# A change to a kernel

A Trainium2 kernel in raw Bass for eight cores. Each change is traced through the code before it is run; then its result is given, and at the end why.

## The inputs

From the reference program:

~~~python
D_MODEL = 1024
BATCH = 8
SEQ = 4096
DEPTH = 1
HEAD_DIM = 64
A_HEADS = D_MODEL // (2 * HEAD_DIM)
A_KV_HEADS = max(1, A_HEADS // 4)
A_WINDOW = 128
B_HEADS = D_MODEL // (2 * HEAD_DIM)
B_PATTERNS = ((128, 1), (512, 4), (2048, 16))
BLOCK = 128
ROPE_THETA = 10000.0
EPS = 1e-6
NEG = -1e30
A_WIDTH = A_HEADS * HEAD_DIM
A_KV_WIDTH = A_KV_HEADS * HEAD_DIM
B_WIDTH = B_HEADS * HEAD_DIM
MIX_WIDTH = A_WIDTH + B_WIDTH
IN_SPLITS = (A_WIDTH, A_KV_WIDTH, A_KV_WIDTH, A_WIDTH, B_WIDTH, B_WIDTH, B_WIDTH, B_WIDTH)
IN_WIDTH = sum(IN_SPLITS)
def setup_inputs(seed: int = 0) -> dict:
    key = jax.random.key(seed)
    ks = jax.random.split(key, 10)
    f32 = jnp.float32
    x = jax.random.normal(ks[0], (BATCH, SEQ, D_MODEL), f32)
    norm_gain = 1.0 + 0.1 * jax.random.normal(ks[1], (DEPTH, D_MODEL), f32)
    w_in = jax.random.normal(ks[2], (DEPTH, D_MODEL, IN_WIDTH), f32) * D_MODEL ** -0.5
    q_norm_a = 1.0 + 0.1 * jax.random.normal(ks[3], (DEPTH, HEAD_DIM), f32)
    k_norm_a = 1.0 + 0.1 * jax.random.normal(ks[4], (DEPTH, HEAD_DIM), f32)
    sinks_a = 0.5 * jax.random.normal(ks[5], (DEPTH, A_HEADS), f32)
    q_norm_b = 1.0 + 0.1 * jax.random.normal(ks[6], (DEPTH, HEAD_DIM), f32)
    k_norm_b = 1.0 + 0.1 * jax.random.normal(ks[7], (DEPTH, HEAD_DIM), f32)
    w_out = jax.random.normal(ks[8], (DEPTH, MIX_WIDTH, D_MODEL), f32) * MIX_WIDTH ** -0.5
    return {"x": x, "norm_gain": norm_gain, "w_in": w_in,
            "q_norm_a": q_norm_a, "k_norm_a": k_norm_a, "sinks_a": sinks_a,
            "q_norm_b": q_norm_b, "k_norm_b": k_norm_b, "w_out": w_out}
~~~

## The kernel

This version passes the check below. Parts that the changes do not touch are left out, as marked.

~~~python
import math
import numpy as np
import ml_dtypes
import concourse.bass as bass
import concourse.mybir as mybir
from collections import namedtuple
from contextlib import ExitStack
from concourse.bass_utils import run_bass_kernel_spmd
F32 = mybir.dt.float32
BF16 = mybir.dt.bfloat16
AF = mybir.ActivationFunctionType
ALU = mybir.AluOpType
S = 4096
D = 1024
E_IN = 3328
NCORES = 8
EPS = 1e-6
TB = 512
NTB = S // TB
NR, NA, NJJ = 4, 4, 32
C_QA, C_KA, C_VA, C_GA, C_QB, C_KB, C_VB, C_GB = 0, 512, 640, 768, 1280, 1792, 2304, 2816
QA, QB, KB = ([(_c + 128 * _i, _g, _k, _t + _i) for _i in range(4)]
              for _c, _g, _k, _t in ((C_QA, 0, "q", 0), (C_QB, 2, "q", 4), (C_KB, 3, "k", 1)))
QK = [(C_KA, 1, "k", 0), QA[0], QA[1], KB[0], QA[2], QA[3], KB[1], QB[0], QB[1], KB[2], QB[2], KB[3], QB[3]]
NQK = len(QK)
# ... lines 26 to 30 left out
def make_groups():
    groups = []
    add = lambda n, kind, *which: groups.extend((n, kind, i) for i in which)
    add(0, "qk", 0, 1, 2)
    add(1, "turn", 0, 1, 2, 3)
    add(1, "qk", 0, 1, 2)
    for pair in ((3, 6), (4, 5)):
        for n in range(2):
            add(n, "qk", *pair)
    for n in range(2):
        add(n, "gate", 0, 1)
    add(0, "qk", 7, 8)
    add(1, "qk", 7, 8)
    for n in range(2):
        add(n, "gate", 2, 3)
    for i in range(2):
        add(i, "va", 0)
        add(0, "vb", 2 * i)
        add(0, "qk", 9 + i)
        add(0, "vb", 2 * i + 1)
        add(1, "qk", 9 + i)
    for n in range(2):
        add(n, "gate", 4, 5)
    for i in range(2):
        add(1, "vb", 2 * i)
        add(0, "qk", 11 + i)
        add(1, "vb", 2 * i + 1)
        add(1, "qk", 11 + i)
    for n in range(2):
        add(n, "gate", 6, 7)
    for n in range(2, NTB):
        for i in range(NQK):
            add(n, "qk", i)
# ... lines 64 to 70 left out
GROUPS = make_groups()
NG = len(GROUPS)
of_kind = lambda kind: [(_n, _i) for _n, _kind, _i in GROUPS if _kind == kind]
CHUNKS, VTILES, GATES = of_kind("qk"), of_kind("vb"), of_kind("gate")
CHAIN, VTILE, GATED = ({_x: _k for _k, _x in enumerate(_list)} for _list in (CHUNKS, VTILES, GATES))
TURNED = {_i: _g for _g, (_n, _kind, _i) in enumerate(GROUPS) if _kind == "turn"}
GEND = [1 + max(_g for _g in range(NG) if GROUPS[_g][0] == _n) for _n in range(NTB)]
FIRST_CHUNK = [0, 0] + [_n * NQK for _n in range(2, NTB)]
LAST_GATES = [(0, 6)] + [(_n, 4) for _n in range(2, NTB)]
LAST_CHUNKS = [2 * NQK - 1] + [(_n + 1) * NQK - 1 for _n in range(2, NTB)]
def chunks_beside(lag, all_gates):
    beside, left = [], []
    for n, kind, i in GROUPS:
        now = []
        if kind == "qk":
            left.append(CHAIN[n, i])
            now = left[:-lag]
        elif kind == "gate" and (all_gates or (n, i) in LAST_GATES):
            now = left
        left = left[len(now):]
        beside.append(now)
    return beside
def build_nc():
    nc = bass.Bass("TRN2", target_bir_lowering=False)
    dt = lambda name, shape, dtype, kind: nc.dram_tensor(name, shape, dtype, kind=kind).ap()
    x = dt("x", [S, D], F32, "ExternalInput")
    w_in = dt("w_in", [D, E_IN], F32, "ExternalInput")
    w_out = dt("w_out", [D, D], F32, "ExternalInput")
    gain_b = dt("gain_b", [128, D], F32, "ExternalInput")
    gvec = dt("gvec", [128, 4], F32, "ExternalInput")
    sinks_rep = dt("sinks_rep", [128, 4], F32, "ExternalInput")
    cosT = dt("cosT", [128, S], F32, "ExternalInput")
# ... lines 103 to 109 stand in the diff
    KTs = dt("KTs", [5, 128, S], BF16, "Internal")
    GTs = dt("GTs", [8, 128, S], BF16, "Internal")
    VAs = dt("VAs", [S, 128], BF16, "Internal")
    VBs = dt("VBs", [S, 4, 128], BF16, "Internal")
    MTs = dt("MTs", [8, 128, S // 2], BF16, "Internal")
    with ExitStack() as ctx:
        sem = lambda n: ctx.enter_context(nc.semaphore(n))
        sems = lambda n, k: [sem(f"{n}{i}") for i in range(k)]
        sb = lambda n, s, d: ctx.enter_context(nc.sbuf_tensor(n, s, d))
        early = dict(Qc0=sb("Qc0", [128, S // NWIN], BF16), Kc0=sb("Kc0", [128, S], BF16),
                     Gc0=sb("Gc0", [128, S // NWIN], BF16), V1_0=sb("V1_0", [128, 17, 128], BF16),
                     mask_a=sb("mask_a", [128, 2, 512], BF16), ones_sb=sb("ones_sb", [128, 64], BF16),
                     sinkb=sb("sinkb", [128, 4], F32))
        with ExitStack() as c1:
            PB = projection_buffers(nc, c1)
        AB = attention_buffers(nc, ctx, early)
        OB = output_buffers(nc, ctx)
# ... lines 127 to 133 stand in the diff
        def tensor(e):
            P["tensor"](e)
            A["tensor"](e)
            O["tensor"](e)
        def scalar(e):
            P["scalar"](e)
            A["scalar"](e)
            O["scalar"](e)
        def vector(e):
            P["vector"](e)
            A["vector"](e)
            O["vector"](e)
        def gpsimd(e):
            P["gpsimd"](e)
            A["gpsimd"](e)
        def sync(e):
            P["sync"](e, lambda: A["sync"](e, True))
            A["sync"](e, False)
            O["sync"](e)
        with nc.Block() as block:
            block.tensor(tensor)
            block.scalar(scalar)
            block.vector(vector)
# ... lines 157 to 179 stand in the diff
        kp16=[sb(f"kp16_{i}", [128, TB], BF16) for i in range(NKP)],
# ... lines 181 to 200 stand in the diff
    s_tr, s_x0, s_x1v, s_x1s = sem("s_tr"), sem("s_x0"), sem("s_x1v"), sem("s_x1s")
    is_q = lambda k: QK[CHUNKS[k][1]][2] == "q"
    position = lambda n, i: CHAIN[n, i] - FIRST_CHUNK[n]
    qs_of_slot = lambda k: sum(is_q(x) for x in range(k % NSO, k + 1, NSO))
    ks_upto = lambda k: sum(not is_q(x) for x in range(k + 1))
    def wait_o16_free(e, k):
        if k >= NSO:
            if is_q(k - NSO):
                e.wait_ge(d_o16[k % NSO], 16 * qs_of_slot(k - NSO))
            else:
                e.wait_ge(s_kp, ks_upto(k - NSO))
    def wait_pj_free(e, g):
        if g < NPJ:
            return
        n, kind, i = GROUPS[g - NPJ]
        if kind == "qk":
            e.wait_ge(s_ta, CHAIN[n, i] + 1)
        elif kind == "vb":
            e.wait_ge(s_vb, VTILE[n, i] + 1)
        elif kind == "va":
            e.wait_ge(s_va, n + 1)
        elif kind == "turn":
# ... lines 223 to 228 stand in the diff
        if n == 0:
            e.wait_ge(s_x0, 4)
        elif n == 1:
            e.wait_ge(s_x1v, 2)
            e.wait_ge(s_x1s, 2)
        else:
            wait_turned(e, n)
    def wait_turned(e, n):
        e.wait_ge(d_xsT[n % NXB], 64 * len(range(n, 1, -NXB)))
    def load_x_tile(e, k):
        xv = T["x"].rearrange("(n j a r) d -> n r a j d", j=NJJ, a=NA, r=NR)
        for a in range(NA):
            e.dma_start(out=xt[k % NXT][32 * a:32 * a + 32, :], in_=xv[k // 4][k % 4][a]).then_inc(d_xt[k % NXT], 16)
    def stored(e, n):
        for s in range(NSO):
            e.wait_ge(d_o16[s], 16 * sum(is_q(k) for k in range(s, n * NQK, NSO)))
        for s in range(NKP):
            e.wait_ge(d_kp[s], 16 * len(range(s, ks_upto(n * NQK - 1), NKP)))
        for s in range(NSG):
            e.wait_ge(d_g16[s], 16 * len(range(s, n * 8, NSG)))
        for s in range(NVS):
            e.wait_ge(d_vst[s], 16 * len(range(s, n * 4, NVS)))
        for s in range(2):
            e.wait_ge(d_vast[s], 16 * len(range(s, n, 2)))
    def tensor(e):
        def project_fm(n, g, col):
            wait_pj_free(e, g)
            wait_xsT(e, n)
            if n == 0:
                e.wait_ge(d_w[wblock(col)], 16)
            for dc in range(8):
# ... lines 260 to 274 stand in the diff
                e.wait_ge(d_w[wblock(C_VB)], 16)
                e.wait_ge(d_w[wblock(C_VB + 256)], 16)
            for dc in range(8):
                i = e.matmul(pj(g)[:], lhsT=xsT[n % NXB][:, dc, j * 128:(j + 1) * 128], rhs=w16[:, dc, C_VB:C_VB + 512],
                             start=(dc == 0), stop=(dc == 7))
            i.then_inc(s_pj, 1)
        def project_va(n, g):
            wait_pj_free(e, g)
            for j in range(4):
                for dc in range(8):
                    i = e.matmul(pj(g)[:, 128 * j:128 * j + 128], lhsT=xsT[n % NXB][:, dc, j * 128:(j + 1) * 128],
                                 rhs=w16[:, dc, C_VA:C_VA + 128], start=(dc == 0), stop=(dc == 7))
            i.then_inc(s_pj, 1)
        def turn_x(g, j):
            wait_pj_free(e, g)
            e.wait_ge(s_xs16, 4 + j + 1)
            for c in range(8):
                i = e.transpose(out=tr_ps[g % NPJ][:, c, :], in_=xs16[j][:, c * 128:(c + 1) * 128], identity=ident_sb[:])
            i.then_inc(s_pj, 1)
        e.wait_ge(d_ident, 16)
        for j in range(4):
            e.wait_ge(s_xs16, j + 1)
            for c in range(8):
                i = e.transpose(out=tr_ps[j][:, c, :], in_=xs16[j][:, c * 128:(c + 1) * 128], identity=ident_sb[:])
            i.then_inc(s_tr, 1)
        for g, (n, kind, i) in enumerate(GROUPS):
            if kind == "qk":
                project_fm(n, g, QK[i][0])
            elif kind == "vb":
                project_vb(n, g, i)
            elif kind == "va":
                project_va(n, g)
            elif kind == "turn":
                turn_x(g, i)
# ... lines 309 to 315 stand in the diff
            if k >= 1:
                e.wait_ge(s_ss, k)
            e.activation(out=junk16[:], in_=xt[k % NXT][:], func=AF.Square, accum_out=ss[:, k:k + 1]).then_inc(s_ss, 1)
        def rms(k0, k1):
            e.wait_ge(s_ss, k1)
            e.activation(out=rstd[:, k0:k1], in_=ss[:, k0:k1], func=AF.Ln, scale=1.0 / D, bias=EPS).then_inc(s_ln, k1 - k0)
            e.wait_ge(s_ln, k1)
            e.activation(out=rstd[:, k0:k1], in_=rstd[:, k0:k1], func=AF.Exp, scale=-0.5).then_inc(s_rs, k1 - k0)
        def square_and_copy(n, g, i):
            k = CHAIN[n, i]
# ... lines 326 to 337 stand in the diff
        def inverse_norm(k):
            cs = k % NCH
            e.wait_ge(s_ms, k + 1)
            if k >= NCH:
                e.wait_ge(s_o16, k - NCH + 1)
            e.activation(out=rinv[cs][:], in_=ms_ps[k % 2][:], func=AF.Ln, bias=EPS).then_inc(s_lnv, 1)
            e.wait_ge(s_lnv, k + 1)
            e.activation(out=rinv[cs][:], in_=rinv[cs][:], func=AF.Exp, scale=-0.5,
                         bias=(-math.log(8.0) if is_q(k) else 0.0)).then_inc(s_rinv, 1)
        def gate(g, x):
            s = x % NSG
            e.wait_ge(s_pj, g + 1)
            if x >= NSG:
                e.wait_ge(d_g16[s], 16 * (x // NSG))
            e.activation(out=g16[s][:], in_=pj(g)[:], func=AF.Silu).then_inc(s_g16, 1)
        def store_gate(x):
            n, gi = GATES[x]
            e.wait_ge(s_g16, x + 1)
            e.dma_start(out=T["GTs"][gi][:, n * TB:(n + 1) * TB], in_=g16[x % NSG][:]).then_inc(d_g16[x % NSG], 16)
        def keep_turned(j):
            e.wait_ge(s_tr, j + 1)
            e.activation(out=xsT[0][:, :, j * 128:(j + 1) * 128], in_=tr_ps[j][:], func=AF.Copy).then_inc(s_x0, 1)
        def keep_second(g, j):
            e.wait_ge(s_pj, g + 1)
            e.activation(out=xsT[1][:, :, j * 128:(j + 1) * 128], in_=tr_ps[g % NPJ][:], func=AF.Copy).then_inc(s_x1s, 1)
        e.dma_start(out=ident_sb[:], in_=T["ident"]).then_inc(d_ident, 16)
        e.dma_start(out=gainb[:], in_=T["gain_b"]).then_inc(d_gain, 16)
# ... lines 365 to 371 left out
        beside = chunks_beside(2, True)
        for g, (n, kind, i) in enumerate(GROUPS):
            if kind == "qk" and i == 0 and 1 < n < NTB - 1:
                rms(4 * (n + 1), 4 * (n + 2))
            for k in beside[g]:
                inverse_norm(k)
            if kind == "qk":
# ... lines 379 to 389 left out
            elif kind == "gate":
# ... lines 391 to 396 left out
                elif 1 < n < NTB - 2 and i >= 4:
                    squares(4 * (n + 2) + i - 4)
        store_gate(len(GATES) - 1)
    def vector(e):
        def scale_x(k):
            e.wait_ge(s_rs, k + 1)
            if k >= 4:
                if k < 8:
                    e.wait_ge(s_tr, k - 3)
                elif k < 12:
                    e.wait_ge(s_pj, TURNED[k - 8] + 1)
# ... lines 408 to 411 left out
            e.scalar_tensor_tensor(out=xs16[k % 4][:], in0=xt[k % NXT][:], scalar=rstd[:, k:k + 1], in1=gainb[:],
                                   op0=ALU.mult, op1=ALU.mult).then_inc(s_xs16, 1)
        def rotate_cos(n, g, i):
            k = CHAIN[n, i]
            cs, gc = k % NCH, QK[i][1]
            e.wait_ge(s_qc, k + 1)
            if i == 0:
                e.wait_ge(d_cs[n % 2], 32 * (n // 2 + 1))
            if k >= NCH:
                e.wait_ge(s_tc, k - NCH + 1)
            e.scalar_tensor_tensor(out=ta[cs][:], in0=pj(g)[:], scalar=gv[:, gc:gc + 1], in1=cosb[n % 2][:],
# ... lines 423 to 432 stand in the diff
            if k >= NCH:
                e.wait_ge(s_o16, k - NCH + 1)
            e.tensor_tensor(out=tc[k % NCH][:], in0=ta[k % NCH][:], in1=tb[k % NCH][:], op=ALU.add).then_inc(s_tc, 1)
        def normalise(k):
# ... lines 437 to 439 left out
            e.tensor_tensor(out=o16[k % NSO][:], in0=tc[k % NCH][:], in1=rinv[k % NCH][:],
                            op=ALU.mult).then_inc(s_o16, 1)
        def copy_vb(n, g, j):
            k = VTILE[n, j]
            e.wait_ge(s_pj, g + 1)
            if k >= NVS:
                e.wait_ge(d_vst[k % NVS], 16 * (k // NVS))
            e.tensor_copy(out=vst[k % NVS][:], in_=pj(g)[:].rearrange("p (m e) -> p m e", m=4)).then_inc(s_vb, 1)
        def copy_va(n, g):
            e.wait_ge(s_pj, g + 1)
            if n >= 2:
                e.wait_ge(d_vast[n % 2], 16 * (n // 2))
            e.tensor_copy(out=vast[n % 2][:], in_=pj(g)[:].rearrange("p (j e) -> p j e", j=4)).then_inc(s_va, 1)
        def keep_turned(j):
            e.wait_ge(s_tr, j + 1)
            e.tensor_copy(out=xsT[0][:, :, j * 128:(j + 1) * 128], in_=tr_ps[j][:]).then_inc(s_x0, 1)
        def keep_second(g, j):
            e.wait_ge(s_pj, g + 1)
            e.tensor_copy(out=xsT[1][:, :, j * 128:(j + 1) * 128], in_=tr_ps[g % NPJ][:]).then_inc(s_x1v, 1)
        scale_x(0)
        scale_x(1)
        keep_turned(0)
# ... lines 462 to 468 stand in the diff
            elif kind == "va":
                copy_va(n, g)
            elif kind == "turn":
# ... lines 472 to 481 stand in the diff
                normalise(k)
            if kind == "qk":
                p = position(n, i)
                if n < 2 and 20 <= p < 24:
                    scale_x(8 + p - 20)
                elif 1 < n < NTB - 1 and i in (1, 3, 5, 7):
# ... lines 488 to 493 stand in the diff
            if x >= NKP:
                e.wait_ge(d_kp[x % NKP], 16 * (x // NKP))
            e.tensor_copy(out=kp16[x % NKP][:].rearrange("p (j a r) -> p r a j", a=NA, r=NR),
                          in_=o16[k % NSO][:].rearrange("p (r a j) -> p r a j", a=NA, r=NR)).then_inc(s_kp, 1)
        for b, c in enumerate(WCOLS):
            if b < 2:
                e.wait_ge(d_xt[b], 64)
            elif b == 2:
                e.wait_ge(d_xt[1], 128)
# ... lines 503 to 510 stand in the diff
        vav = T["VAs"].rearrange("(n j a r) e -> n a j r e", j=NJJ, a=NA, r=NR)
        def load_x(k):
            if k >= NXT:
                e.wait_ge(s_xs16, k - NXT + 1)
            load_x_tile(e, k)
        def load_tables(n):
            if n >= 2:
                e.wait_ge(s_tb, CHAIN[n - 2, NQK - 1] + 1)
            e.dma_start(out=cosb[n % 2][:], in_=T["cosT"][:, n * TB:(n + 1) * TB]).then_inc(d_cs[n % 2], 16)
            e.dma_start(out=sinb[n % 2][:], in_=T["sinT"][:, n * TB:(n + 1) * TB]).then_inc(d_cs[n % 2], 16)
        def store_qk(k):
            n, i = CHUNKS[k]
            cols = slice(n * TB, (n + 1) * TB)
            if is_q(k):
                e.wait_ge(s_o16, k + 1)
                e.dma_start(out=T["QTs"][QK[i][3]][:, cols], in_=o16[k % NSO][:]).then_inc(d_o16[k % NSO], 16)
            else:
                x = ks_upto(k) - 1
                e.wait_ge(s_kp, x + 1)
                e.dma_start(out=T["KTs"][QK[i][3]][:, cols], in_=kp16[x % NKP][:]).then_inc(d_kp[x % NKP], 16)
        def store_vb(n, j):
            k = VTILE[n, j]
            e.wait_ge(s_vb, k + 1)
            e.dma_start(out=vbv[n][j], in_=vst[k % NVS][:]).then_inc(d_vst[k % NVS], 16)
        def store_va(n):
            e.wait_ge(s_va, n + 1)
            e.dma_start(out=vav[n], in_=vast[n % 2][:]).then_inc(d_vast[n % 2], 16)
        def turn_x(k):
            n, j = k // 4, k % 4
            e.wait_ge(s_xs16, k + 1)
            if n >= NXB and j == 0:
                e.wait_ge(s_pj, GEND[n - NXB])
# ... lines 543 to 556 stand in the diff
            for k in beside[g]:
                store_qk(k)
            if kind == "qk":
                p = position(n, i)
                if n < 2 and 12 <= p < 16:
# ... lines 562 to 567 left out
                if 1 < n < NTB - 1 and i in (3, 5, 7, 9):
                    turn_x(4 * (n + 1) + (i - 3) // 2)
                    if n + 2 < NTB:
                        load_x(4 * (n + 2) + (i - 3) // 2)
            elif kind == "vb":
                store_vb(n, i)
            elif kind == "va":
                store_va(n)
            elif kind == "gate" and i == 4 and n == NTB - 2:
                load_first_pair()
    return dict(tensor=tensor, scalar=scalar, vector=vector, gpsimd=gpsimd, sync=sync, stored=stored,
                s_pj=s_pj, s_g16=s_g16, s_lnv=s_lnv, s_tb=s_tb, s_va=s_va)
M_A1, M_B1, M_B4, M_B4F, M_B16, M_B16F = range(6)
NMASK = 6
LAG, NP = 3, 6
NWIN, NU = 2, 16
Job = namedtuple("Job", "u w c dil n r half mask col0 group first last")
Group = namedtuple("Group", "u w c kind n r last fin")
def make_jobs():
    jobs, groups = [], []
    for u in range(NU):
# ... lines 589 to 599 left out
        for kind, n, r, work in plans:
            for i, (dil, jn, jr, half, mask, col0) in enumerate(work):
                jobs.append(Job(u, w, c, dil, jn, jr, half, mask, col0, len(groups), i == 0, i == len(work) - 1))
            fin = sum(g.kind == "tok" for g in groups)
# ... lines 604 to 608 left out
NFIN = sum(g.kind == "tok" for g in GROUPS_OUT)
UEND = [1 + max(k for k, j in enumerate(JOBS) if j.u == u) for u in range(NU)]
FEND = [4 * (u + 1) for u in range(NU)]
KLOAD = [6 * (u // 8) + (u % 8 // 2 if u % 8 < 4 else u % 8 - 2) for u in range(NU)]
# ... lines 613 to 615 left out
NMX = 4
def attention_buffers(nc, ctx, E):
    sb = lambda n, s, d: ctx.enter_context(nc.sbuf_tensor(n, s, d))
    W = S // NWIN
    B = dict(E)
    B["Pb"] = [sb(f"Pb{i}", [128, 2, 512], BF16) for i in range(NP)]
    B["tot"] = [sb(f"tot{i}", [128, 2, TB], F32) for i in range(2)]
    B["Rt"] = [sb(f"Rt{i}", [128, TB], F32) for i in range(2)]
    B["M1"] = [sb(f"M1_{i}", [128, TB], F32) for i in range(2)]
    B["Mx"] = [sb(f"Mx{i}", [128, TB], BF16) for i in range(NMX)]
    B["Qc"] = [E["Qc0"], sb("Qc1", [128, W], BF16)]
    B["Kc"] = [E["Kc0"], sb("Kc1", [128, S], BF16)]
    B["Gc"] = [E["Gc0"], sb("Gc1", [128, W], BF16)]
    B["V1"] = [E["V1_0"], sb("V1_1", [128, 17, 128], BF16)]
    B["V4"] = [sb(f"V4_{i}", [128, 4, 5, 128], BF16) for i in range(2)]
    B["V16"] = [sb(f"V16_{i}", [128, 16, 2, 128], BF16) for i in range(2)]
    B["mask_b"] = sb("mask_b", [128, NMASK - 1, 2, 512], BF16)
    B["acc"] = sb("acc", [128, 2, W], F32)
    B["mixw"] = sb("mixw", [128, 8, W], BF16)
    B["wo16"] = sb("wo16", [128, 8, D], BF16)
    ps = lambda n: ctx.enter_context(nc.psum_tensor(n, [128, 2, 512], F32))
    B["st_ps"] = [ps(f"st_ps{i}") for i in range(2)]
    B["ol_ps"] = [ps(f"ol_ps{i}") for i in range(2)]
    return B
def attend(nc, sem, sems, T, B, P, d_wo):
    W = S // NWIN
    mask_a, mask_b, sinkb, ones_sb, wo16 = B["mask_a"], B["mask_b"], B["sinkb"], B["ones_sb"], B["wo16"]
    Qc, Kc, Gc, V1, V4, V16 = B["Qc"], B["Kc"], B["Gc"], B["V1"], B["V4"], B["V16"]
    Pb, acc, tot, Rt, M1, Mx, mixw, st_ps, ol_ps = (B[n] for n in ("Pb", "acc", "tot", "Rt", "M1", "Mx", "mixw", "st_ps", "ol_ps"))
    d_c2, d_mb = sem("d_c2"), sem("d_mb")
    d_q, d_k, d_g, d_mx = sems("d_q", 2), sems("d_k", 2), sems("d_g", 2), sems("d_mx", NMX)
    d_v1, d_v4, d_v16 = sems("d_v1", 2), sems("d_v4", 2), sems("d_v16", 2)
    s_sink, s_ones = sem("s_sink"), sem("s_ones")
    s_st, s_exp, s_mask, s_pv = sem("s_st"), sem("s_exp"), sem("s_mask"), sem("s_pv")
# ... lines 650 to 657 stand in the diff
        return sum(G.c >= 4 for G in GROUPS_OUT[:g])
    def wait_banks_free(e, g):
        if g < 2:
            return
        if GROUPS_OUT[g - 2].c >= 4:
            e.wait_ge(s_read, b_groups(g - 1))
        else:
            e.wait_ge(s_m1, GROUPS_OUT[g - 2].fin + 1)
    def tensor(e):
        def scores(k):
            J = JOBS[k]
            sl, st, keys = J.u % 2, st_ps[k % 2], Kc[KLOAD[J.u] % 2]
            if k == 0:
# ... lines 671 to 677 stand in the diff
            quarter = lambda t: t.rearrange("p (n r i) -> p n r i", r=NR, i=128)
            def qk(t0, queries, col, width):
                for h in range(2):
                    p = slice(64 * h, 64 * h + 64)
                    i = e.matmul(st[:, h, col:col + width], lhsT=keys[p, t0:t0 + 127 * J.dil + 1:J.dil],
                                 rhs=queries(Qc[sl][p, :]), start=True, stop=True)
                return i
            nq = J.n - 4 * J.w
            if J.dil == 1:
                def run(kb, qb, m, col):
                    return qk(TB * J.n + 128 * kb, lambda t: tokens(t)[:, nq, :, 8 * qb:8 * (qb + m)], col, 128 * m)
# ... lines 689 to 693 left out
            elif J.dil == 4:
                def res(n, r, col):
                    return qk(TB * n + r, lambda t: quarter(t)[:, nq, r, :], col, 128)
# ... lines 697 to 703 left out
            else:
                def res16(w, a, col):
                    return qk(W * w + 4 * a + J.r, lambda t: tokens(t)[:, :, 4 * J.r + a, :], col, 128)
# ... lines 707 to 714 left out
        def values(k):
            J = JOBS[k]
            sl, pb, ol = J.u % 2, Pb[k % NP], ol_ps[J.group % 2]
            first_of_unit = k == 0 or JOBS[k - 1].u != J.u
            e.wait_ge(s_mask, k + 1)
            if J.dil == 16 and first_of_unit:
                e.wait_ge(d_v16[sl], 256 * sum(v % 8 >= 4 for v in range(sl, J.u + 1, 2)))
            if J.dil == 1 and J.half == 0 and J.n == 4 * J.w:
                values_loaded(e, J.u)
            if J.dil == 4 and J.half == 0 and J.n == 4 * J.w:
                e.wait_ge(d_v4[sl], 64 * sum(v % 8 >= 4 for v in range(sl, J.u + 1, 2)))
            if k == 0:
                e.wait_ge(s_ones, 1)
                e.wait_ge(P["s_lnv"], NTB * NQK)
                e.wait_ge(P["s_tb"], NTB * NQK)
                e.wait_ge(P["s_va"], NTB)
# ... lines 731 to 755 left out
            elif J.dil == 4:
                def res(n, r, col):
                    tile = heads(V4[sl][:, r, n - 4 * J.w + 1, :])
# ... lines 759 to 792 left out
    def scalar(e):
# ... lines 794 to 796 left out
        def exponentials(k):
            J = JOBS[k]
# ... lines 799 to 802 left out
        def reciprocal(g):
            G = GROUPS_OUT[g]
# ... lines 805 to 821 left out
    def vector(e):
        def mask(k):
            J = JOBS[k]
# ... lines 825 to 830 left out
            e.tensor_tensor(out=Pb[k % NP][:, :, J.col0:], in0=Pb[k % NP][:, :, J.col0:],
                            in1=m[:, :, J.col0:], op=ALU.mult).then_inc(s_mask, 1)
        def keep_residues(g):
            G = GROUPS_OUT[g]
# ... lines 835 to 837 left out
            dst = acc[:].rearrange("p t (n r i) -> p t n r i", r=NR, i=128)[:, :, :, G.r, :]
            src = ol_ps[g % 2][:].rearrange("p t (n i) -> p t n i", i=128)
            e.tensor_copy(out=dst, in_=src).then_inc(s_read, 1)
        def add_residues(g):
            G = GROUPS_OUT[g]
# ... lines 843 to 847 left out
            e.tensor_tensor(out=tot[f % 2][:], in0=ol_ps[g % 2][:], in1=acc[:, :, TB * nq:TB * nq + TB],
                            op=ALU.add).then_inc(s_read, 1)
        def divide(g):
            G = GROUPS_OUT[g]
# ... lines 852 to 856 left out
            e.tensor_tensor(out=M1[f % 2][:], in0=num, in1=Rt[f % 2][:], op=ALU.mult).then_inc(s_m1, 1)
# ... lines 858 to 867 left out
    def gpsimd(e):
        e.memset(ones_sb[:], 1.0).then_inc(s_ones, 1)
        wo_view = T["w_out"].rearrange("(c p) e -> p c e", p=128)
        for G in GROUPS_OUT:
# ... lines 872 to 874 left out
            if f == 8:
                P["stored"](e, NTB)
                e.wait_ge(P["s_pj"], NG)
# ... lines 878 to 881 left out
            if G.w == 0:
                if f >= NMX:
                    e.wait_ge(d_mx[b], 16 * (f // NMX))
                e.tensor_tensor(out=Mx[b][:], in0=M1[f % 2][:], in1=Gc[G.u % 2][:, TB * nq:TB * nq + TB], op=ALU.mult).then_inc(s_mg, 1)
                e.wait_ge(s_mg, f + 1)
                e.dma_start(out=T["MTs"][G.c][:, TB * G.n:TB * G.n + TB], in_=Mx[b][:]).then_inc(d_mx[b], 16)
            else:
                e.tensor_tensor(out=mixw[:, G.c, TB * nq:TB * nq + TB], in0=M1[f % 2][:], in1=Gc[G.u % 2][:, TB * nq:TB * nq + TB],
                                op=ALU.mult).then_inc(s_mg, 1)
        for b in range(NMX):
            e.wait_ge(d_mx[b], 16 * (NFIN // 2 // NMX))
    def mixed(e, n):
        f = FEND[8 * (n // 4) + 6] + n % 4
        if n < NTB // 2:
            e.wait_ge(d_mx[f % NMX], 16 * (f // NMX + 1))
        else:
            e.wait_ge(s_mg, f + 1)
    def done(e, b):
        if b < 2:
            e.wait_ge(s_exp, NJ)
# ... lines 902 to 907 stand in the diff
            sl = i % 2
            if i >= 2:
# ... lines 910 to 926 stand in the diff
            if i >= 2:
                e.wait_ge(s_pv, UEND[last_of(VLOAD, i - 2)])
            t1, n1 = (W * w - 128, 17) if w else (0, 16)
            e.dma_start(out=V1[sl][:, 17 - n1:, :], in_=v_rows(0 if c < 4 else c - 3)[t1:W * (w + 1), :].rearrange(
                "(b i) e -> i b e", i=128)).then_inc(d_v1[sl], 16)
# ... lines 932 to 935 left out
        def load_values16(u):
            w, c, sl = u // 8, u % 8, u % 2
            wait_strided_free(u)
            keys = v_rows(c - 3)[0:W * (w + 1), :].rearrange("(b i r) e -> r i b e", i=128, r=16)
            for r in range(16):
                e.dma_start(out=V16[sl][:, r, 0:w + 1, :], in_=keys[r]).then_inc(d_v16[sl], 16)
        def load_values4(u):
            w, c, sl = u // 8, u % 8, u % 2
            wait_strided_free(u)
            t4, n4 = (W - TB, 5) if w else (0, 4)
            keys = v_rows(c - 3)[t4:W * (w + 1), :].rearrange("(b i r) e -> r i b e", i=128, r=4)
            for r in range(4):
                e.dma_start(out=V4[sl][:, r, 5 - n4:, :], in_=keys[r]).then_inc(d_v4[sl], 16)
        def load_gates(u):
            if u >= 2:
                e.wait_ge(s_mg, FEND[u - 2])
            e.dma_start(out=Gc[u % 2][:], in_=T["GTs"][u % 8][:, W * (u // 8):W * (u // 8) + W]).then_inc(d_g[u % 2], 16)
        if first:
            P["stored"](e, NTB // 2)
            e.dma_start(out=mask_a[:], in_=T["masks"][M_A1]).then_inc(d_c2, 16)
            e.dma_start(out=sinkb[:], in_=T["sinks_rep"]).then_inc(d_c2, 16)
# ... lines 957 to 961 left out
        e.wait_ge(P["s_pj"], NG)
        for u in range(1, NU):
            c = u % 8
            if first_of(KLOAD, u):
# ... lines 966 to 979 left out
            if u == 1:
                P["stored"](e, NTB)
                e.dma_start(out=mask_b[:], in_=T["masks"][1:].rearrange("m p h f -> p m h f")).then_inc(d_mb, 16)
    return dict(tensor=tensor, scalar=scalar, vector=vector, gpsimd=gpsimd, sync=sync, mixed=mixed, done=done)
def output_buffers(nc, ctx):
    sb = lambda n, s, d: ctx.enter_context(nc.sbuf_tensor(n, s, d))
    return dict(mt=[sb(f"mt{i}", [128, 8, TB], BF16) for i in range(2)],
                x3=[sb(f"x3_{i}", [128, D], F32) for i in range(NX)])
NX = 4
def output(nc, sem, sems, T, B, A, d_wo):
    NT = 4 * NTB
    mt, x3, wo16, mixw = B["mt"], B["x3"], B["wo16"], B["mixw"]
    o3 = [B["acc"][:].rearrange("p t (i d) -> p (t i) d", d=D)[:, i, :] for i in range(4)]
    op_ps = B["st_ps"] + B["ol_ps"]
    d_mt, d_x3, d_o3 = sems("d_mt", 2), sems("d_x3", NX), sems("d_o3", 4)
    s_op, s_o3 = sem("s_op"), sem("s_o3")
    def tensor(e):
        e.wait_ge(d_wo, 8 * 16)
        for k in range(NT):
            n, j, pb = k // 4, k % 4, op_ps[k % 4]
            if n < NTB // 2:
# ... lines 1001 to 1003 left out
            rows = mt[n % 2][:, :, j * 128:(j + 1) * 128] if n < NTB // 2 else mixw[:, :, (4 * (n - NTB // 2) + j) * 128:][:, :, :128]
# ... lines 1005 to 1021 left out
    def scalar(e):
        ov = T["out"].rearrange("(n j a r) d -> n r a j d", j=NJJ, a=NA, r=NR)
# ... lines 1024 to 1029 left out
    def sync(e):
        xv = T["x"].rearrange("(n j a r) d -> n r a j d", j=NJJ, a=NA, r=NR)
        mt_view = T["MTs"].rearrange("c p t -> p c t")
        def load_mt(n):
# ... lines 1034 to 1036 left out
            e.dma_start(out=mt[n % 2][:], in_=mt_view[:, :, n * TB:(n + 1) * TB]).then_inc(d_mt[n % 2], 16)
# ... lines 1038 to 1045 left out
        for n in range(NTB):
            if n + 1 < NTB // 2:
# ... lines 1048 to 1050 left out
                if k + NX < NT:
                    load_x(k + NX)
    return dict(tensor=tensor, scalar=scalar, vector=vector, sync=sync)
_NC_CACHE = {}
# ... lines 1055 to 1060 stand in the diff
    pos = token_order().astype(np.float32)
    ang = (pos[:, None] * inv[None, :]).astype(np.float32)
    cos = np.cos(ang.astype(np.float64)).astype(np.float32)
# ... lines 1064 to 1070 stand in the diff
    keys = lambda t0, dil=1: t0 + dil * np.arange(128)
    def seen(k, q, dil, reach):
        d = q[None, :] - k[:, None]
        return ((d >= 0) & (d <= reach * dil) & (d % dil == 0)).astype(np.float32)
    def row(reach):
        return np.concatenate([seen(keys(384), runs(1, 0), 1, reach), seen(keys(512), runs(1, 0, 2), 1, reach),
                               seen(keys(640), runs(1, 1), 1, reach)], axis=1)
    q4, q16 = tok[1].reshape(NR, -1)[0], tok[4:8, 0].reshape(-1)
    prev4, diag4 = seen(keys(0, 4), q4, 4, 128), seen(keys(512, 4), q4, 4, 128)
    prev16, diag16 = seen(keys(0, 16), q16, 16, 128), seen(keys(2048, 16), q16, 16, 128)
    tiles = {M_A1: row(127), M_B1: row(128), M_B4: np.concatenate([prev4, diag4] * 2, axis=1),
# ... lines 1082 to 1098 stand in the diff
        _NC_CACHE["nc"] = build_nc()
    nc = _NC_CACHE["nc"]
    cst = _consts()
# ... lines 1102 to 1110 stand in the diff
    return np.stack([np.asarray(r["out"], dtype=np.float32) for r in res.results], axis=0)
~~~

## The check

Each version is built for the chip and then run in the instruction-level simulator with its race detector on. The run must end, and the outputs must be finite and agree with the reference within bounds. A version can fail by a data race, a semaphore race, a deadlock, NaN or inf, wrong values, a read of memory that it has not written, or a refusal by the build. The simulator fills memory that was never written with NaN and refuses most reads of bytes that still belong to an earlier tile. The race detector takes semaphore waits and drains, with what follows from them, as order. Queue order serves between TensorE's matmuls and transposes, except in the row-tile case below; on another engine it does not order a compute instruction's write after an earlier compute instruction's read, whatever the distance. It also counts as data races, when nothing orders them, two engines on one PSUM bank and 32-partition quadrant, reads included; two matmuls from different row tiles of one tiling mode into one bank and quadrant; and two Pool instructions in which different Q7 cores both read or both write the same 16 partitions, the cores being counted from each operand's start partition. A wait on an engine's compute instruction covers its earlier compute instructions. Most reads of SBUF or PSUM bytes last written under another tensor's name are refused, padding included.

## Change 1, to the kernel above

~~~diff
--- before.py
+++ after.py
@@ -103,7 +103,6 @@
     sinT = dt("sinT", [128, S], F32, "ExternalInput")
     masks = dt("masks", [NMASK, 128, 2, 512], BF16, "ExternalInput")
     bones = dt("bones", [128, 128], BF16, "ExternalInput")
-    rmat = dt("rmat", [128, 128], BF16, "ExternalInput")
     ident = dt("ident", [128, 128], BF16, "ExternalInput")
     out = dt("out", [S, D], F32, "ExternalOutput")
     QTs = dt("QTs", [8, 128, S], BF16, "Internal")
@@ -127,7 +126,7 @@
         OB.update(st_ps=AB["st_ps"], ol_ps=AB["ol_ps"], wo16=AB["wo16"], acc=AB["acc"], mixw=AB["mixw"])
         d_wo = sem("d_wo")
         P = project(nc, sem, sems, dict(x=x, w_in=w_in, gain_b=gain_b, gvec=gvec, cosT=cosT, sinT=sinT, bones=bones,
-                                        rmat=rmat, ident=ident, QTs=QTs, KTs=KTs, GTs=GTs, VAs=VAs, VBs=VBs), PB)
+                                        ident=ident, QTs=QTs, KTs=KTs, GTs=GTs, VAs=VAs, VBs=VBs), PB)
         A = attend(nc, sem, sems, dict(masks=masks, sinks_rep=sinks_rep, w_out=w_out, QTs=QTs, KTs=KTs, GTs=GTs,
                                        VAs=VAs, VBs=VBs, MTs=MTs), AB, P, d_wo)
         O = output(nc, sem, sems, dict(x=x, MTs=MTs, out=out), OB, A, d_wo)
@@ -157,23 +156,23 @@
             block.gpsimd(gpsimd)
             block.sync(sync)
     return nc
-NXT, NXB, NCH, NSO, NSG, NVS, NPJ, NKP = 4, 3, 5, 6, 4, 4, 4, 2
+NXT, NXB, NCH, NSO, NSG, NSQ, NVS, NPJ, NKP = 4, 3, 5, 6, 4, 3, 3, 6, 2
 def projection_buffers(nc, c1):
     sb = lambda n, s, d: c1.enter_context(nc.sbuf_tensor(n, s, d))
     with ExitStack() as c0:
-        tr_ps = [c0.enter_context(nc.psum_tensor(f"tr_ps{i}", [128, 8, 128], BF16)) for i in range(4)]
+        tr_ps = [c0.enter_context(nc.psum_tensor(f"tr_ps{i}", [128, 8, 128], BF16)) for i in range(NPJ)]
     ps = lambda n, s: c1.enter_context(nc.psum_tensor(n, s, F32))
     return dict(
         w16=sb("w16", [128, 8, E_IN], BF16), gainb=sb("gainb", [128, D], F32), gv=sb("gv", [128, 4], F32),
-        bones_sb=sb("bones_sb", [128, 128], BF16), rmat_sb=sb("rmat_sb", [128, 128], BF16),
-        ident_sb=sb("ident_sb", [128, 128], BF16),
+        bones_sb=sb("bones_sb", [128, 128], BF16), ident_sb=sb("ident_sb", [128, 128], BF16),
         xt=[sb(f"xt{i}", [128, D], F32) for i in range(NXT)],
         xs16=[sb(f"xs16_{i}", [128, D], BF16) for i in range(4)],
         junk16=sb("junk16", [128, D], BF16), ss=sb("ss", [128, 32], F32), rstd=sb("rstd", [128, 32], F32),
         xsT=[sb(f"xsT{i}", [128, 8, TB], BF16) for i in range(NXB)],
         cosb=[sb(f"cosb{i}", [128, TB], F32) for i in range(2)], sinb=[sb(f"sinb{i}", [128, TB], F32) for i in range(2)],
-        sq16=[sb(f"sq16_{i}", [128, TB], BF16) for i in range(NCH)],
+        sq16=[sb(f"sq16_{i}", [128, TB], BF16) for i in range(NSQ)],
         qc16=[sb(f"qc16_{i}", [128, TB], BF16) for i in range(NCH)],
+        qr16=[sb(f"qr16_{i}", [128, TB], BF16) for i in range(NCH)],
         rinv=[sb(f"rinv{i}", [128, TB], F32) for i in range(NCH)], ta=[sb(f"ta{i}", [128, TB], F32) for i in range(NCH)],
         tb=[sb(f"tb{i}", [128, TB], F32) for i in range(NCH)], tc=[sb(f"tc{i}", [128, TB], F32) for i in range(NCH)],
         o16=[sb(f"o16_{i}", [128, TB], BF16) for i in range(NSO)],
@@ -181,20 +180,21 @@
         g16=[sb(f"g16_{i}", [128, TB], BF16) for i in range(NSG)],
         vst=[sb(f"vst{i}", [128, 4, 128], BF16) for i in range(NVS)], vast=[sb(f"vast{i}", [128, 4, 128], BF16) for i in range(2)],
         tr_ps=tr_ps, pj_ps=[ps(f"pj_ps{i}", [128, TB]) for i in range(NPJ)],
-        ms_ps=[ps(f"ms_ps{i}", [128, TB]) for i in range(2)], rot_ps=[ps(f"rot_ps{i}", [128, TB]) for i in range(2)])
+        ms_ps=[ps(f"ms_ps{i}", [128, TB]) for i in range(2)])
 def project(nc, sem, sems, T, B):
-    w16, gainb, gv, bones_sb, rmat_sb, ident_sb = (B[n] for n in ("w16", "gainb", "gv", "bones_sb", "rmat_sb", "ident_sb"))
+    w16, gainb, gv, bones_sb, ident_sb = (B[n] for n in ("w16", "gainb", "gv", "bones_sb", "ident_sb"))
     xt, xs16, junk16, ss, rstd, xsT = (B[n] for n in ("xt", "xs16", "junk16", "ss", "rstd", "xsT"))
-    cosb, sinb, sq16, qc16, rinv, ta, tb, tc = (B[n] for n in ("cosb", "sinb", "sq16", "qc16", "rinv", "ta", "tb", "tc"))
+    cosb, sinb, sq16, qc16, qr16, rinv, ta, tb, tc = (
+        B[n] for n in ("cosb", "sinb", "sq16", "qc16", "qr16", "rinv", "ta", "tb", "tc"))
     o16, kp16, g16, vst, vast = (B[n] for n in ("o16", "kp16", "g16", "vst", "vast"))
-    tr_ps, pj_ps, ms_ps, rot_ps = (B[n] for n in ("tr_ps", "pj_ps", "ms_ps", "rot_ps"))
+    tr_ps, pj_ps, ms_ps = (B[n] for n in ("tr_ps", "pj_ps", "ms_ps"))
     d_w, d_ident, d_gain = sems("d_w", len(WCOLS)), sem("d_ident"), sem("d_gain")
     d_xt, d_cs = sems("d_xt", NXT), sems("d_cs", 2)
-    d_const = sem("d_const")
+    d_const, d_qr = sem("d_const"), sems("d_qr", NCH)
     d_o16, d_kp, d_g16, d_vst = sems("d_o16", NSO), sems("d_kp", NKP), sems("d_g16", NSG), sems("d_vst", NVS)
     d_vast, d_xsT = sems("d_vast", 2), sems("d_xsT", NXB)
     s_ss, s_ln, s_rs, s_xs16 = sem("s_ss"), sem("s_lnss"), sem("s_rstd"), sem("s_xs16")
-    s_pj, s_ms, s_rot = sem("s_pj"), sem("s_ms"), sem("s_rot")
+    s_pj, s_ms = sem("s_pj"), sem("s_ms")
     s_sq, s_qc, s_lnv, s_rinv = sem("s_sq"), sem("s_qc"), sem("s_lnv"), sem("s_rinv")
     s_ta, s_tb, s_tc, s_o16, s_kp = sem("s_ta"), sem("s_tb"), sem("s_tc"), sem("s_o16"), sem("s_kp")
     s_g16, s_vb, s_va = sem("s_g16"), sem("s_vb"), sem("s_va")
@@ -223,6 +223,8 @@
             e.wait_ge(s_x1s if i % 2 else s_x1v, i // 2 + 1)
         else:
             e.wait_ge(s_g16, GATED[n, i] + 1)
+    def wait_halves_swapped(e, k):
+        e.wait_ge(d_qr[k % NCH], 32 * (k // NCH + 1))
     def pj(g):
         return pj_ps[g % NPJ]
     def wait_xsT(e, n):
@@ -260,15 +262,11 @@
                 i = e.matmul(pj(g)[:], lhsT=w16[:, dc, col:col + 128], rhs=xsT[n % NXB][:, dc, :],
                              start=(dc == 0), stop=(dc == 7))
             i.then_inc(s_pj, 1)
-        def norm_and_rotate(k):
+        def mean_squares(k):
             e.wait_ge(s_sq, k + 1)
             if k >= 2:
                 e.wait_ge(s_lnv, k - 1)
-            e.matmul(ms_ps[k % 2][:], lhsT=bones_sb[:], rhs=sq16[k % NCH][:], start=True, stop=True).then_inc(s_ms, 1)
-            e.wait_ge(s_qc, k + 1)
-            if k >= 2:
-                e.wait_ge(s_tb, k - 1)
-            e.matmul(rot_ps[k % 2][:], lhsT=rmat_sb[:], rhs=qc16[k % NCH][:], start=True, stop=True).then_inc(s_rot, 1)
+            e.matmul(ms_ps[k % 2][:], lhsT=bones_sb[:], rhs=sq16[k % NSQ][:], start=True, stop=True).then_inc(s_ms, 1)
         def project_vb(n, g, j):
             wait_pj_free(e, g)
             if n == 0:
@@ -309,7 +307,7 @@
             else:
                 project_fm(n, g, GATE[i])
             if g and GROUPS[g - 1][1] == "qk":
-                norm_and_rotate(CHAIN[GROUPS[g - 1][0], GROUPS[g - 1][2]])
+                mean_squares(CHAIN[GROUPS[g - 1][0], GROUPS[g - 1][2]])
     def scalar(e):
         def squares(k):
             e.wait_ge(d_xt[k % NXT], 64 * (k // NXT + 1))
@@ -326,12 +324,12 @@
             cs = k % NCH
             e.wait_ge(s_pj, g + 1)
             if k == 0:
-                e.wait_ge(d_const, 3 * 16)
+                e.wait_ge(d_const, 2 * 16)
+            if k >= NSQ:
+                e.wait_ge(s_ms, k - NSQ + 1)
+            e.activation(out=sq16[k % NSQ][:], in_=pj(g)[:], func=AF.Square).then_inc(s_sq, 1)
             if k >= NCH:
-                e.wait_ge(s_ms, k - NCH + 1)
-            e.activation(out=sq16[cs][:], in_=pj(g)[:], func=AF.Square).then_inc(s_sq, 1)
-            if k >= NCH:
-                e.wait_ge(s_rot, k - NCH + 1)
+                wait_halves_swapped(e, k - NCH)
             gc = QK[i][1]
             e.activation(out=qc16[cs][:], in_=pj(g)[:], func=AF.Identity,
                          scale=gv[:, gc:gc + 1]).then_inc(s_qc, 1)
@@ -423,10 +421,10 @@
                                    op0=ALU.mult, op1=ALU.mult).then_inc(s_ta, 1)
         def rotate_sin(k):
             n = CHUNKS[k][0]
-            e.wait_ge(s_rot, k + 1)
+            wait_halves_swapped(e, k)
             if k >= NCH:
                 e.wait_ge(s_tc, k - NCH + 1)
-            e.tensor_tensor(out=tb[k % NCH][:], in0=rot_ps[k % 2][:], in1=sinb[n % 2][:], op=ALU.mult).then_inc(s_tb, 1)
+            e.tensor_tensor(out=tb[k % NCH][:], in0=qr16[k % NCH][:], in1=sinb[n % 2][:], op=ALU.mult).then_inc(s_tb, 1)
         def add(k):
             e.wait_ge(s_ta, k + 1)
             e.wait_ge(s_tb, k + 1)
@@ -462,7 +460,7 @@
         scale_x(2)
         keep_turned(1)
         scale_x(3)
-        added, beside = chunks_beside(1, True), chunks_beside(3, True)
+        turned, added, beside = chunks_beside(2, True), chunks_beside(3, True), chunks_beside(4, True)
         for g, (n, kind, i) in enumerate(GROUPS):
             if kind == "vb":
                 copy_vb(n, g, i)
@@ -472,10 +470,10 @@
                 scale_x(4 + i)
                 if i % 2 == 0:
                     keep_second(g, i)
-            if g and GROUPS[g - 1][1] == "qk":
-                rotate_sin(CHAIN[GROUPS[g - 1][0], GROUPS[g - 1][2]])
             if kind == "qk":
                 rotate_cos(n, g, i)
+            for k in turned[g]:
+                rotate_sin(k)
             for k in added[g]:
                 add(k)
             for k in beside[g]:
@@ -488,6 +486,12 @@
                     scale_x(4 * (n + 1) + i // 2)
     def gpsimd(e):
         w_view = T["w_in"].rearrange("(c p) e -> p c e", p=128)
+        def swap_halves(k):
+            e.wait_ge(s_qc, k + 1)
+            if k >= NCH:
+                e.wait_ge(s_tb, k - NCH + 1)
+            for p in (0, 64):
+                e.dma_start(out=qr16[k % NCH][p:p + 64, :], in_=qc16[k % NCH][64 - p:128 - p, :]).then_inc(d_qr[k % NCH], 16)
         def to_token_order(k):
             x = ks_upto(k) - 1
             e.wait_ge(s_o16, k + 1)
@@ -503,8 +507,9 @@
             e.dma_start(out=w16[:, :, c:c + 256], in_=w_view[:, :, c:c + 256]).then_inc(d_w[b], 16)
         for k in range(NTB * NQK):
             p = position(*CHUNKS[k])
-            for x in range(k - 4, k + 1) if k in LAST_CHUNKS else (k - 4,):
-                if p >= 4 and not is_q(x):
+            swap_halves(k)
+            for x in range(k - 6, k + 1) if k in LAST_CHUNKS else (k - 6,):
+                if p >= 6 and not is_q(x):
                     to_token_order(x)
     def sync(e, load_first_pair):
         vbv = T["VBs"].rearrange("(n j a r) m e -> n r a j m e", j=NJJ, a=NA, r=NR)
@@ -543,14 +548,14 @@
             e.dma_start_transpose(out=xsT[n % NXB][:, :, j * 128:(j + 1) * 128], in_=xs16[k % 4][:]).then_inc(d_xsT[n % NXB], 16)
         for k in range(2):
             load_x(k)
-        for dst, src in ((gv, "gvec"), (bones_sb, "bones"), (rmat_sb, "rmat")):
+        for dst, src in ((gv, "gvec"), (bones_sb, "bones")):
             e.dma_start(out=dst[:], in_=T[src]).then_inc(d_const, 16)
         e.wait_ge(d_xt[1], 64)
         load_tables(0)
         for k in range(4, 8):
             load_x(k)
         load_tables(1)
-        beside = chunks_beside(5, False)
+        beside = chunks_beside(7, False)
         for g, (n, kind, i) in enumerate(GROUPS):
             if kind == "qk" and i == 0 and 1 < n < NTB - 1:
                 load_tables(n + 1)
@@ -650,8 +655,7 @@
     s_read = sem("s_read")
     s_ln, s_rec, s_m1, s_mg = sem("s_ln"), sem("s_rec"), sem("s_m1"), sem("s_mg")
     def keys_loaded(e, u):
-        i = KLOAD[u]
-        e.wait_ge(d_k[i % 2], 16 * sum(2 if x % 6 < 2 else 1 for x in range(i % 2, i + 1, 2)))
+        e.wait_ge(d_k[KLOAD[u] % 2], 32 * (KLOAD[u] // 2 + 1))
     def values_loaded(e, u):
         e.wait_ge(d_v1[VLOAD[u] % 2], 16 * (VLOAD[u] // 2 + 1))
     def b_groups(g):
@@ -671,7 +675,7 @@
                 e.wait_ge(P["s_g16"], 8 * NTB)
             if k == 0 or JOBS[k - 1].u != J.u:
                 keys_loaded(e, J.u)
-                e.wait_ge(d_q[sl], 16 * (J.u // 2 + 1))
+                e.wait_ge(d_q[sl], 32 * (J.u // 2 + 1))
             if k >= 2:
                 e.wait_ge(s_exp, k - 1)
             tokens = lambda t: t.rearrange("p (n q j) -> p n q j", q=16, j=NJJ)
@@ -902,6 +906,7 @@
         else:
             e.wait_ge(s_read, b_groups(len(GROUPS_OUT)))
     def sync(e, first):
+        of_head = lambda t, h: t.rearrange("(t h i) s -> h t i s", t=2, h=2)[h]
         v_rows = lambda m: T["VBs"][:, m - 1, :] if m else T["VAs"]
         def load_keys(u):
             w, c, i = u // 8, u % 8, KLOAD[u]
@@ -910,17 +915,16 @@
                 e.wait_ge(s_st, UEND[last_of(KLOAD, i - 2)])
             k0 = 0 if w == 0 or c >= 4 else W - TB
             ks = slice(k0, W * (w + 1))
-            if c < 4:
-                src = T["KTs"][0][64 * (c // 2):64 * (c // 2) + 64, ks]
-                e.dma_start(out=Kc[sl][0:64, ks], in_=src).then_inc(d_k[sl], 16)
-                e.dma_start(out=Kc[sl][64:128, ks], in_=src).then_inc(d_k[sl], 16)
-            else:
-                e.dma_start(out=Kc[sl][:, ks], in_=T["KTs"][c - 3][:, ks]).then_inc(d_k[sl], 16)
+            for h in range(2):
+                src = of_head(T["KTs"][0], c // 2) if c < 4 else of_head(T["KTs"][c - 3], h)
+                e.dma_start(out=Kc[sl][64 * h:64 * h + 64, ks], in_=src[:, :, ks]).then_inc(d_k[sl], 16)
         def load_queries(u):
             w, c, sl = u // 8, u % 8, u % 2
             if u >= 2:
                 e.wait_ge(s_st, UEND[u - 2])
-            e.dma_start(out=Qc[sl][:], in_=T["QTs"][c][:, W * w:W * w + W]).then_inc(d_q[sl], 16)
+            for h in range(2):
+                e.dma_start(out=Qc[sl][64 * h:64 * h + 64, :],
+                            in_=of_head(T["QTs"][c], h)[:, :, W * w:W * w + W]).then_inc(d_q[sl], 16)
         def load_values(u):
             w, c, i = u // 8, u % 8, VLOAD[u]
             sl = i % 2
@@ -1055,6 +1059,8 @@
 def token_order():
     n, r, a, j = np.meshgrid(np.arange(NTB), np.arange(NR), np.arange(NA), np.arange(NJJ), indexing="ij")
     return (TB * n + 16 * j + 4 * a + r).reshape(-1)
+def features():
+    return np.arange(128).reshape(2, 2, 32).transpose(1, 0, 2).reshape(-1)
 def _consts():
     half = 32
     inv = (np.float32(10000.0) ** (-np.arange(half, dtype=np.float32) / np.float32(half))).astype(np.float32)
@@ -1064,7 +1070,7 @@
     sin = np.sin(ang.astype(np.float64)).astype(np.float32)
     idx = np.arange(128) % 32
     cosT = np.ascontiguousarray(cos[:, idx].T)
-    sinT = np.ascontiguousarray(sin[:, idx].T)
+    sinT = np.ascontiguousarray((sin[:, idx] * np.where(np.arange(128) < 64, -1, 1)).T.astype(np.float32))
     bf = ml_dtypes.bfloat16
     tok = token_order().reshape(NTB, NR * NA, NJJ)
     runs = lambda n, b, m=1: tok[n, :, 8 * b:8 * (b + m)].reshape(-1)
@@ -1082,17 +1088,9 @@
              M_B4F: np.concatenate([diag4] * 4, axis=1), M_B16: np.concatenate([prev16, diag16] * 2, axis=1),
              M_B16F: np.concatenate([diag16] * 4, axis=1)}
     masks = np.stack([np.stack([tiles[i], tiles[i]], axis=1) for i in range(NMASK)]).astype(bf)
-    head = np.arange(128) // 64
+    head = features() // 64
     bones = ((head[:, None] == head[None, :]).astype(np.float32) / 64.0).astype(bf)
-    rmat = np.zeros((128, 128), np.float32)
-    for do in range(128):
-        h, d = do // 64, do % 64
-        if d < 32:
-            rmat[h * 64 + d + 32, do] = -1.0
-        else:
-            rmat[h * 64 + d - 32, do] = 1.0
-    rmat = rmat.astype(bf)
-    return dict(cosT=cosT, sinT=sinT, masks=masks, bones=bones, rmat=rmat, ident=np.eye(128, dtype=np.float32).astype(bf))
+    return dict(cosT=cosT, sinT=sinT, masks=masks, bones=bones, ident=np.eye(128, dtype=np.float32).astype(bf))
 def kernel(x, norm_gain, w_in, q_norm_a, k_norm_a, sinks_a, q_norm_b, k_norm_b, w_out):
     x = np.asarray(x, dtype=np.float32)
     if "nc" not in _NC_CACHE:
@@ -1102,9 +1100,12 @@
     f32 = lambda a: np.ascontiguousarray(np.asarray(a, dtype=np.float32))
     gain_b = np.ascontiguousarray(np.broadcast_to(f32(norm_gain).reshape(1, D), (128, D)))
     gvec = np.stack([np.tile(f32(q_norm_a).reshape(64), 2), np.tile(f32(k_norm_a).reshape(64), 2),
-                     np.tile(f32(q_norm_b).reshape(64), 2), np.tile(f32(k_norm_b).reshape(64), 2)], axis=1)
+                     np.tile(f32(q_norm_b).reshape(64), 2), np.tile(f32(k_norm_b).reshape(64), 2)], axis=1)[features()]
+    columns = np.arange(E_IN)
+    for c, _, _, _ in QK:
+        columns[c:c + 128] = c + features()
     sinks_rep = np.ascontiguousarray(np.repeat(f32(sinks_a).reshape(4, 2).T, 64, axis=0))
-    common = dict(w_in=f32(w_in).reshape(D, E_IN), w_out=f32(w_out).reshape(D, D), gain_b=gain_b,
+    common = dict(w_in=np.ascontiguousarray(f32(w_in).reshape(D, E_IN)[:, columns]), w_out=f32(w_out).reshape(D, D), gain_b=gain_b,
                   gvec=np.ascontiguousarray(gvec), sinks_rep=sinks_rep, **cst)
     in_maps = [dict(x=np.ascontiguousarray(x[i]), **common) for i in range(NCORES)]
     res = run_bass_kernel_spmd(nc, in_maps, core_ids=list(range(NCORES)))
~~~

### Trace

1. The hunks in order.
 - `rmat` input, `rmat_sb` and `rot_ps` go.
 - Constants: NSQ=3 is new, NVS 4→3, NPJ 4→6; `tr_ps` and `pj_ps` get six banks each; `sq16` three slots; `qr16` five slots.
 - `s_rot` goes; `d_qr` (NCH semaphores) and `wait_halves_swapped` come.
 - PE: `mean_squares` replaces `norm_and_rotate`.
 - ACT: `sq16` by NSQ, the `qc16` reuse wait on `d_qr`, `d_const` 2*16.
 - DVE: `rotate_sin` reads `qr16` and moves to lag 2; `add` goes to lag 3, `normalise` to lag 4.
 - Pool: `swap_halves`, and `to_token_order` at k-6.
 - Sync: stores at lag 7, constants without `rmat`.
 - Attention: `d_k` and `d_q` count 32 per load, `of_head` loads.
 - Host: `features()`, signed `sinT`, permuted `gvec` and `w_in` columns.

2. PSUM room. `tr_ps[i]` is 8*128*2 = 2048 B, one bank; six share space with the six `pj_ps`, and `ms_ps` takes two more: eight banks. Group 0 writes `pj_ps[0]` after `wait_xsT` has seen `s_x0 >= 4`, so the first four transposes have been read. The turn at g=6 reuses bank 0 after `s_ta` for group 0; `rotate_cos` waits `s_qc`, which covers ACT's reads. Closed.

3. SBUF room is near the limit, so in bytes. Early buffers: 4096+8192+4096+4352+2048+128+16 = 22928. Projection: w16 53248, gainb 4096, gv 16, bones and ident 512, xt 16384, xs16 8192, junk 2048, ss and rstd 256, xsT 24576, tables 8192, sq 3072, qc 5120, qr 5120, rinv 10240, ta/tb/tc 30720, o16 6144, kp 2048, g16 4096, vst 3072, vast 2048 = 189200. The total is 212128, against the Trainium skill's SBUF figure of about 208 KiB (212992). It fits, barely.

4. Is the swap ordered and right? `qr16[0:64]` takes `qc16[64:128]` and the reverse; both increments make 32 per use, and `wait_halves_swapped` asks `32 * (k // NCH + 1)`. The next write of the slot waits `s_tb >= k - NCH + 1`, which follows DVE's full wait, so no count can be met early. The full count means the data has landed, as the skill's DMA page states. ACT rewrites `qc16` only after the swap. `tensor_tensor` with bf16 and fp32 SBUF inputs starting at partition 0 is legal.

5. Host layout. `features()` orders first halves of both heads, then second halves; the partner is 64 partitions away and the sign is -1 below 64. `bones` uses the same order. `of_head` with (t h i) undoes it on load. `d_q` and `d_k` gain 32 per load and the waits match. Closed.

6. The lags: can each engine reach what another waits for? `wait_o16_free` gates the reuse of `o16[k % NSO]`, NSO=6. For a q chunk k-6 it is `e.wait_ge(d_o16[k % NSO], 16 * qs_of_slot(k - NSO))`, so `normalise(k)` needs `store_qk(k-6)`. The printed body of `normalise` omits three lines, but it is the only visible writer of `o16`, and this helper is named for that slot. Sync now stores with `chunks_beside(7, False)`: at chunk k, `left[:-7]` ends at k-7. So chunk k-6 is stored only at chunk k+1's group. DVE uses `chunks_beside(4, True)`: any gate empties the list, so `normalise(k)` is issued at the gate right after chunk k. That ordering is one store short at every gate; whether it blocks depends on what sync meets between the gate and chunk k+1.

7. Run the first pair. CHUNKS: 0-2 = (0,0),(0,1),(0,2); 3-5 = (1,0),(1,1),(1,2); 6,7 = (0,3),(0,6); 8,9 = (1,3),(1,6); 10,11 = (0,4),(0,5); 12,13 = (1,4),(1,5); then gates 0,1. There `normalise(13)` needs chunk 7 = (0,6), `KB[1]`, a k: `s_kp` from Pool, which runs `to_token_order(7)` at its k=13 trip. `normalise(11)` needs q chunk 5, stored at chunk 12. These gates pass.

8. Next: 14,15 = (0,7),(0,8); 16,17 = (1,7),(1,8); then gate (0,2). DVE flushes through 17 there. `normalise(16)` needs chunk 10, `QK[4]` = `QA[2]`, stored at sync's chunk 17 step. `normalise(17)` needs chunk 11 = (0,5), `QK[5]` = `QA[3]`, a q. Slot 17 % 6 = 5; `qs_of_slot(11)` counts chunks 5 and 11, both q, so the wait is `d_o16[5] >= 32`. `store_qk(5)` has given 16; the other 16 comes only from `store_qk(11)`.

9. Where is `store_qk(11)` issued? At chunk 17 sync's list ends at 10; gates are no flush for sync except `LAST_GATES` (0,6). So it comes at chunk 18 = (0,9). The groups between are gates (0,2),(0,3),(1,2),(1,3), then `add(i, "va", 0)` and `add(0, "vb", 2 * i)`, then qk 9. At va sync runs `store_va(0)`: `e.wait_ge(s_va, n + 1)`, so 1.

10. Who raises `s_va`? Only `copy_va(0)` on DVE, in the va group, after gate (0,2)'s group. DVE is held at gate (0,2) inside `normalise(17)`. The skill's PSUM page calls VectorE's queue strict FIFO, and sync's program likewise has the wait ahead of the store. So DVE waits for sync's `store_qk(11)`, and sync waits for DVE's `copy_va(0)`. No other engine stores chunk 11. The old lag of 5 issued `store_qk(11)` at chunk 16, before the gate; the cycle is new.

11. Remaining place: at attention's start, scores wait only on `s_g16`, while pj banks 4 and 5 now lie under `ol_ps`. The group order of the last token blocks is left out, so whether a late DVE read there goes uncovered stays open. It would come long after block 0.

12. The wait cycle in steps 8 to 10 follows from fixed program order, on every schedule, in the first token-block pair, before any attention or output. The forecast is a hang.

Verdict before the run: it deadlocks (chance of passing: 4 in 100).

### Result

The version deadlocked.

~~~text
DeadlockException: Deadlock detected!
simulate(): machine quiescent with 5 timeline(s) still parked — deadlock:
  Core 0: DVE waits for SP, SP waits for DVE.
  Core 0: DVE is stuck at I-11731 (EventSemaphore, just before kernel.py:438): d_o165 (Sem133) is 16 and must be >= 32. SP I-15258 (DMACopy, kernel.py:531) would add 16, but comes 5 instructions after I-15253, where SP is stuck; 9 more instructions would add to it.
  Core 0: SP is stuck at I-15253 (EventSemaphore, just before kernel.py:542): s_va (Sem165) is 0 and must be >= 1. DVE I-11734 (TensorCopy, kernel.py:450) would add 1, but comes 3 instructions after I-11731, where DVE is stuck; 7 more instructions would add to it.
  Core 0: PE is stuck at I-571 (EventSemaphore, just before kernel.py:276): s_va (Sem165) is 0 and must be >= 1. DVE I-11734 (TensorCopy, kernel.py:450) would add 1, but comes 3 instructions after I-11731, where DVE is stuck; 7 more instructions would add to it.
  Core 0: PL is stuck at I-14421 (EventSemaphore, just before kernel.py:494): s_qc (Sem155) is 20 and must be >= 21. ACT I-9075 (Activation, kernel.py:334) would add 1, but comes 4 instructions after I-9071, where ACT is stuck; 83 more instructions would add to it.
  Core 0: ACT is stuck at I-9071 (EventSemaphore, just before kernel.py:330): s_pj (Sem152) is 36 and must be >= 38. PE I-581 (Matmult, kernel.py:276) would add 1, but comes 10 instructions after I-571, where PE is stuck; 175 more instructions would add to it.
~~~

## Trying a fix

Steps 8 to 10 hold: d_o165 at 16, not 32, is normalise(17) lacking store_qk(11); s_va at 0 is SP lacking copy_va. DVE must flush only where SP does. Banks 2 and 3, now last used by groups 206 and 207, likely need s_tb before scores.

~~~diff
--- before.py
+++ after.py
@@ -461,5 +461,5 @@
         keep_turned(1)
         scale_x(3)
-        turned, added, beside = chunks_beside(2, True), chunks_beside(3, True), chunks_beside(4, True)
+        turned, added, beside = chunks_beside(2, True), chunks_beside(3, True), chunks_beside(4, False)
         for g, (n, kind, i) in enumerate(GROUPS):
             if kind == "vb":
@@ -674,4 +674,5 @@
             if k == 0:
                 e.wait_ge(P["s_g16"], 8 * NTB)
+                e.wait_ge(P["s_tb"], NTB * NQK)
             if k == 0 or JOBS[k - 1].u != J.u:
                 keys_loaded(e, J.u)
~~~

normalise(17) moves to chunk 21's group, after SP's store_qk(11) at chunk 18. At LAST_GATES both queues flush in the same group, and the oldest store needs only a chunk normalised before it. The slots of tc and rinv need normalise(k-5), issued at chunk k-1. The s_tb wait orders the last DVE bank reads before scores and depends on no attention work. Left-out group order and a second hidden race are the risks. Chance of passing: 77 in 100.

The patched version passed the check.

The pass bears out the DVE and SP cycle; no chip ran it. The patch cures it and keeps the lags, but DVE no longer empties its `normalise` list at every gate. "DVE must flush only where SP does" is false: by the printed order, an SP lag of 6 would also issue `store_qk(11)` before the gate. The `s_tb` hunk, untested alone, rests on left-out group order and makes the first scores wait for the last rotations; it may order more than needed.

## Why change 1 failed

The deciding rule comes from the code: each engine's program meets its waits in order, so the cycle holds on every schedule. Before the change the store that frees a slot came at least one chunk before the `normalise` that reuses it, so a flush at a gate found it already issued. A chip would hang too: the Trainium skill's page on debugging hangs lists unsatisfiable semaphore waits as a cause.

The trace in hindsight. The cause was right, and steps 8 to 10 decided it.

Step 11 is false in "scores wait only on `s_g16`". At k = 0, `scores` also runs `keys_loaded(e, J.u)` and waits on `d_q[sl]`. `ol_ps` is written by `values`, which at k = 0 waits on `s_lnv`, `s_tb` and `s_va`. The banks more at risk are 2 and 3, under `st_ps[1]`, which `scores(1)` writes; `LAG` at 3 suggests that this comes before any `values`, but the loop that orders them is left out. With `NPJ` at 6 the last four groups no longer go round all the projection banks. Whether a DVE read there was uncovered rests on left-out group order, and no run shows it: the failing version stopped in the first token-block pair, and the patched version already had the added wait.

Step 6 took the place of the `o16` wait in `normalise` from left-out lines; the message's `d_o165` wait confirms it. Its "one store short at every gate" is too broad: at gate (0, 0) chunks 12 and 13 reuse the slots of chunks 6 and 7, both k, which wait for Pool's `s_kp` and not for a store, as step 7 finds for chunk 7. The 212128 bytes of step 3 recount correctly.

To carry over. When a change shifts the lags of stages on different engines, check at each flush point that the store freeing a reused slot is issued before the storing engine waits for anything that the flushing engine does only after that flush. A wait for work that it has already done is harmless.
